# A change to a kernel

A Trainium2 kernel in raw Bass. Each change is traced through the code before it is run; then its result is given, and at the end why.

## The inputs

From the reference program:

~~~python
D_MODEL = 1024
BATCH = 1
SEQ = 512
DEPTH = 1
DEC_BATCH = 1
DEC_SEQ = 32
PAST_LEN = 512
CHUNK = 64
GLA_HEADS = 4
GLA_DV = D_MODEL // 2 // GLA_HEADS
GLA_DK = GLA_DV // 2
GLA_GATE_RANK = 16
GLA_TAU = 16.0
GLA_WIDTH = GLA_HEADS * GLA_DV
SWA_HEAD_DIM = 64
SWA_Q_HEADS = D_MODEL // 2 // SWA_HEAD_DIM
SWA_KV_HEADS = 2
SWA_GROUP = SWA_Q_HEADS // SWA_KV_HEADS
SWA_WIDTH = SWA_Q_HEADS * SWA_HEAD_DIM
WINDOW = 128
WINDOW_CHUNKS = WINDOW // CHUNK
MIX_WIDTH = GLA_WIDTH + SWA_WIDTH
N_GROUPS = 4
EXPERTS_PER_GROUP = 8
EXPERT_FF = 256
TOP_K_INNER = 2
DEEPNORM_ALPHA = (2.0 * DEPTH) ** 0.25
DEEPNORM_BETA = (8.0 * DEPTH) ** -0.25
LN_EPS = 1e-5
NEG_INF = -1e30
IN_SPLITS = (GLA_HEADS * GLA_DK, GLA_HEADS * GLA_DK, GLA_WIDTH, GLA_WIDTH, GLA_GATE_RANK,
             SWA_WIDTH, SWA_KV_HEADS * SWA_HEAD_DIM, SWA_KV_HEADS * SWA_HEAD_DIM)
IN_WIDTH = sum(IN_SPLITS)
kernel_name = "hymba_gla_swa_sink_hmoe_deepnorm_adaln_stream_step"
~~~

The reference program's inputs, by name, type and shape:

~~~text
x_prompt: float32 [1, 512, 1024]
x_sample: float32 [1, 32, 1024]
c_prompt: float32 [1, 1024]
c_sample: float32 [1, 1024]
state_gla: float32 [1, 1, 4, 64, 128]
cache_swa_k: float32 [1, 1, 128, 2, 64]
cache_swa_v: float32 [1, 1, 128, 2, 64]
ada_w: float32 [1, 1024, 6144]
ada_b: float32 [1, 6144]
w_in: float32 [1, 1024, 2320]
gla_a2_w: float32 [1, 16, 256]
gla_a2_b: float32 [1, 256]
gla_norm_w: float32 [1, 128]
swa_sinks: float32 [1, 8]
w_o: float32 [1, 1024, 1024]
ln1_g: float32 [1, 1024]
ln1_b: float32 [1, 1024]
router_g_w: float32 [1, 1024, 4]
router_g_b: float32 [1, 4]
router_e_w: float32 [1, 4, 1024, 8]
router_e_b: float32 [1, 4, 8]
moe_w_gate: float32 [1, 4, 8, 1024, 256]
moe_w_up: float32 [1, 4, 8, 1024, 256]
moe_w_down: float32 [1, 4, 8, 256, 1024]
ln2_g: float32 [1, 1024]
ln2_b: float32 [1, 1024]
~~~

## The kernel

This version passes the check below. Parts that the changes do not touch are left out, as marked.

~~~python
import concourse.bass as bass
from concourse import mybir
from contextlib import ExitStack
def hymba_stream_step(nc, x_prompt, x_sample, c_prompt, c_sample, state_gla, cache_swa_k, cache_swa_v,
                      ada_w, ada_b, w_in, gla_a2_w, gla_a2_b, gla_norm_w, swa_sinks, w_o, ln1_g, ln1_b,
                      router_g_w, router_g_b, router_e_w, router_e_b, moe_w_gate, moe_w_up, moe_w_down,
                      ln2_g, ln2_b,
                      y_prompt, y_sample, state_prompt, k_prompt, v_prompt, state_sample, k_sample, v_sample):
    f32, i32, bf16 = mybir.dt.float32, mybir.dt.int32, mybir.dt.bfloat16
    f32r = mybir.dt.float32r
    ALU = mybir.AluOpType
    ACT = mybir.ActivationFunctionType
    AX = mybir.AxisListType
    P = 128
    D = x_prompt.shape[2]
    KD = D // P
    LP, LS = x_prompt.shape[1], x_sample.shape[1]
    T = LP + LS
    NP = LP // P
    NT = NP + 1
    ROWS = [P] * NP + [LS]
    CH = 64
    NCH = LP // CH
    H, DK, DV = state_gla.shape[2:]
    HD = cache_swa_k.shape[4]
    NQ = swa_sinks.shape[1]
# ... lines 27 to 34 left out
    O_GQ, O_GK, O_GV, O_GR, O_GA = 0, H * DK, 2 * H * DK, 2 * H * DK + H * DV, 2 * H * DK + 2 * H * DV
    RANK = gla_a2_w.shape[1]
    O_SQ = O_GA + RANK
    O_SK = O_SQ + NQ * HD
    O_SV = O_SK + 2 * HD
    UC = 256
# ... lines 41 to 48 left out
    HALF = D // 2
    mod_d = nc.dram_tensor("mod_scratch", [2, 6 * D], f32).ap()
    h2_d = nc.dram_tensor("h2_scratch", [2 * T, HALF], f32).ap()
    yb_d = nc.dram_tensor("expert_rows", [4 * KSTEP, HALF], f32).ap()
    def cols(w, c, n):
        return w[:, c:c + n].rearrange("(k p) n -> p k n", p=P)
    NR = 6
    NR1 = NR - 1
    units = []
    NA1 = 2 * D // UC
    NA = 6 * D // UC
    LEAD = [0, 2, 1, 3]
    for p in LEAD:
        units += [("ada", 2 * p), ("ada", 2 * p + 1)]
    WIN_UNITS = ["gq", "gk", "sq0", "sq1", "kv", "gv0", "gv1", "gr0", "gr1"]
    for w in WIN_UNITS:
        units.append((w, 0))
    NA2 = 5 * D // UC
    for u in range(NA1, NA2):
        units.append(("ada", u))
# ... lines 69 to 75 stand in the diff
        def sb(name, shape, dt=f32):
            return ctx.enter_context(nc.sbuf_tensor(name, shape, dt))
        def sem(name):
            return ctx.enter_context(nc.semaphore(name))
        bank = [ctx.enter_context(nc.psum_tensor(f"bank{i}", [P, 512], f32)) for i in range(8)]
# ... lines 81 to 83 left out
        ring_r = place_r("ring_r", [P, NR, KD * UC])
        ring = sb("ring", [P, NR, KD * UC])
# ... lines 86 to 91 left out
        svt = sb("svt", [P, NT + 1, 2 * HD])
        skt = sb("skt", [P, 2, 2 * HD])
        S_r = place_r("S_r", [P, (NCH + 3) * 2 * DV])
        S = sb("S", [P, NCH + 3, 2, DV])
# ... lines 96 to 99 left out
        adab = sb("adab", [NA, UC])
# ... lines 101 to 108 left out
        nw = sb("nw", [P, DV])
# ... lines 110 to 118 left out
        before = sb("before", [P, P])
# ... lines 120 to 156 left out
        ed, gq, bc, eb, gk, ebn = (area_b(2 + i).rearrange("p (a t) -> p a t", a=2) for i in range(6))
        sqT = area_b(0, 2).rearrange("p (a t) -> p a t", a=4)
        mixS = sqT
        areaC_r = place_r("areaC_r", [P, 9 * D + 256])
# ... lines 161 to 167 stand in the diff
        grg = areaC[:, NT * 512:2 * NT * 512].rearrange("p (j n) -> p j n", j=NT)
        PT = areaC[:, 7 * D:9 * D].rearrange("p (h b q) -> p h b q", h=NQ, b=2)
        z = areaC[:, 5 * D:5 * D + NT * 256].rearrange("p (j n) -> p j n", j=NT)
        zt = areaC[:, 7 * D:7 * D + NT * 256].rearrange("p (j n) -> p j n", j=NT)
        h2Tt = areaC[:, 8 * D + UC:9 * D + UC].rearrange("p (k t) -> p k t", k=KD)
        ytmp = areaC[:, D:2 * D]
        ln1 = areaC[:, 2 * D:4 * D].rearrange("p (a n) -> p a n", a=2)
        LATE = (R - 2) * 3 * KD * UC - (KD * T + 8 * GW)
# ... lines 176 to 184 left out
        late_w = sb("late_w", [P, (R - 2) * 3 * KD * UC])
        xg = sb("xg", [P, 2, HALF])
        xT = sb("xT", [P, 2, 4, P])
        ye = sb("ye", [P, 2, HALF])
        rows_late = S[:, :, :, :].rearrange("p n a v -> p (n a v)")
        gtw = rows_late[:, 0:2 * HALF].rearrange("p (b n) -> p b n", b=2)
        yt = rows_late[:, 2 * HALF:3 * HALF]
        modS = [rows_late[:, 3 * HALF:3 * HALF + D], modrt[:, 0:D], modrt[:, D:2 * D]]
# ... lines 193 to 196 left out
        full = [sem(f"ring_full{i}") for i in range(NR)]
# ... lines 198 to 204 left out
        ada_ev, pe_sc, h_ready = sem("mod_evacuated"), sem("mod_transposed"), sem("h_ready")
        pe_t, t_ev = sem("proj_T_done"), sem("proj_T_evacuated")
        pe_z, z_ev, z_abs, z_ln, l_ready = sem("gate_psum"), sem("gate_evacuated"), sem("z_abs"), sem("z_ln"), sem("loga_ready")
        b_ready, e_ready, gla_ready = sem("b_ready"), sem("exps_ready"), sem("gla_operands_ready")
        pe_tok, tok_ev = sem("proj_tok_done"), sem("proj_tok_evacuated")
# ... lines 210 to 243 left out
        iw_h, iw_l = sem("proj_weights_high"), sem("proj_weights_low")
        s_gt1, s_gt2, s_mods = sem("gt1_rows"), sem("gt2_rows"), sem("mod_rows_sample")
        block = ctx.enter_context(nc.Block())
        def tok(j):
            return slice(P * j, P * j + ROWS[j])
        SUM_BANKS = [(0, 1), (2, 3), (4, 7), (5, 6), (0, 1)]
        def shift_of(k, b):
            return shsc[:, 2 * k + b:2 * k + b + 1]
# ... lines 252 to 258 stand in the diff
            return cols(ada_w[0, u % 2 * HALF:(u % 2 + 1) * HALF], u // 2 * 2 * UC, 2 * UC)
        def unit_src(kind, u):
            if kind == "ada":
                return [(None, ada_half(u))]
            if kind == "wo":
                half = D * 2
                if u < KD // 4:
                    return [(None, w_o[0, 2 * P * u:2 * P * (u + 1), :].rearrange("(k p) n -> p k n", p=P))]
                i0 = 2 * (u - KD // 4)
                return [(g, w_o[0, H * DV + g * 4 * HD + i0 * HD:H * DV + g * 4 * HD + (i0 + 2) * HD, :]
                         .rearrange("(k p) n -> p k n", p=HD)) for g in range(2)]
# ... lines 270 to 280 stand in the diff
        W3 = [moe_w_gate, moe_w_up, moe_w_down]
        SLOT_W = 3 * KD * UC
        def wslot(k):
# ... lines 284 to 286 left out
        def piece(k, r):
            return wslot(k)[:, r * KD * UC:(r + 1) * KD * UC]
        def expert_src(e, r):
            w = W3[r][0].rearrange("g e a b -> (g e) a b")
            w = w[e] if isinstance(e, int) else w[bass.ds(e, 1)].rearrange("o a b -> (o a) b")
            if r < 2:
                return w.rearrange("(h p k) n -> p h k n", h=2, p=P)
# ... lines 294 to 301 stand in the diff
            kind, u = units[n]
            if kind == "ada":
                return pe_mod, turn_of(u // 2) + 1
            if kind == "wo":
                return (wo_used, u + 1) if u < KD // 2 - 1 else (pe_y, NT)
            return LAST[kind]
        NPAIR1, NPAIR2, NPAIR = NA1 // 2, NA2 // 2, NA // 2
# ... lines 309 to 324 stand in the diff
            sp.dma_start(crow[0:KD, :], c_prompt[0, :].rearrange("(k p) -> k p", p=P)).then_inc(s_c, 16)
            sp.dma_start(crow[KD:2 * KD, :], c_sample[0, :].rearrange("(k p) -> k p", p=P)).then_inc(s_c, 16)
            sp.dma_start(adab[:, :], ada_b[0, :].rearrange("(u n) -> u n", n=UC)).then_inc(s_adab, 16)
            for n, (kind, u) in enumerate(units):
                if n == 2:
                    sp.dma_start(x_tok[:, 0:NP, :], x_prompt[0].rearrange("(j p) n -> p j n", p=P)).then_inc(s_x, 16)
                    sp.dma_start(x_tok[0:LS, NP, :], x_sample[0]).then_inc(s_x, 16)
                if n == number[("wo", 0)]:
                    sp.wait_ge(pe_tok, len(TOK))
                    for b in range(2):
                        sp.dma_start(gt2_tiles[0][b].rearrange("p (k n) -> p k n", k=KD // 2), ada_half(NA2 + b)).then_inc(s_gtw[0], 16)
                    sp.dma_start(x_tok[:, 0:NP, :], x_prompt[0].rearrange("(j p) n -> p j n", p=P)).then_inc(s_x, 16)
                    sp.dma_start(x_tok[0:LS, NP, :], x_sample[0]).then_inc(s_x, 16)
                if n == number[("gr0", 0)]:
                    sp.dma_start(rw[:, :, 0:NG], cols(router_g_w[0], 0, NG)).then_inc(s_misc2, 16)
                    for g in range(NG):
# ... lines 341 to 353 stand in the diff
                    else:
                        dst = slot_view(n, KD)
                    sp.dma_start(dst, src).then_inc(full[place(n)], 16)
# ... lines 357 to 363 stand in the diff
            for e, r in ORDER:
                k, n = e % R, e // R
                if e < 2:
                    p = 3 * e + r
# ... lines 368 to 374 stand in the diff
                elif r < 2:
                    sp.wait_ge(pe_gu[k], n)
                else:
                    sp.wait_ge(pe_dn[k], n)
                load(e, k, r)
            sp.wait_ge(ov_ready, 1)
            pairs = sp.value_load(ovi[0:1, 0:1], min_val=0, max_val=NOV // 2)
            for i in range(NOV // 2):
                with sp.If(pairs > i):
                    for b in (E + 2 * i, E + 2 * i + 1):
                        k = b % R
                        e = sp.value_load(ovi[0:1, b - E + 1:b - E + 2], min_val=0, max_val=E - 1)
                        sp.wait_ge(pe_gu[k], b // R)
                        load(e, k, 0)
                        load(e, k, 1)
                        sp.wait_ge(pe_dn[k], b // R)
                        load(e, k, 2)
            for a in range(2):
                sp.wait_ge(s_sc[a], pairs * 16 + 16 * (E // 2))
            rows2 = yb_d.rearrange("(k t h) n -> t k (h n)", k=2, h=2)
            for j in range(NT):
                sp.dma_start(ring[0:ROWS[j], j, :].rearrange("p (k n) -> p k n", k=2),
                             rows2[P * j:P * j + ROWS[j], :, :]).then_inc(s_fin[j], 16)
            for j in range(NT):
                sp.wait_ge(f_o, j + 1)
                dst = y_prompt[0, P * j:P * (j + 1), :] if j < NP else y_sample[0]
                sp.dma_start(dst, x_tok[0:ROWS[j], j, :]).then_inc(s_out, 16)
            sp.wait_ge(s_out, 16 * NT)
        NCONST, NSLOT = 24, 30
        @block.gpsimd
        def _(pool):
# ... lines 406 to 445 left out
            pool.wait_ge(tok_ev, NT)
            pool.dma_start(k_prompt[0, 0].rearrange("t h d -> t (h d)"), skt[:, 0, :]).then_inc(s_kv, 16)
            pool.dma_start(v_prompt[0, 0].rearrange("t h d -> t (h d)"), svt[:, NP - 1, :]).then_inc(s_kv, 16)
# ... lines 449 to 458 left out
            for dst, n in ((state_prompt, NCH), (state_sample, NCH + 2)):
                pool.dma_start(dst[0, 0].rearrange("(a h) k v -> (h k) a v", a=2), S[:, n, :, :]).then_inc(s_kv, 16)
# ... lines 461 to 467 left out
            def store_mod(c, n, staged):
                for t in range(4):
                    dst = mod_d[:, c * D:(c + n) * D].rearrange("b (p t c) -> b p t c", t=4, c=P)[:, :, t, :]
                    pool.dma_start(dst, staged[32 * t:32 * t + 2, :].rearrange("b (p c) -> b p c", c=P)).then_inc(s_mod, 16)
            pool.wait_ge(ada_ev, NPAIR1 + 2)
# ... lines 473 to 475 left out
            pool.wait_ge(ada_ev, NPAIR2)
# ... lines 477 to 494 left out
            for b in range(2):
                for h in range(2):
                    c = 5 * D + h * HALF
                    pool.dma_start(gtw[h * C:(h + 1) * C, b, :], mod_d[b:b + 1, c:c + HALF].to_broadcast([C, HALF])).then_inc(s_gt2, 16)
# ... lines 499 to 531 left out
        def _(act):
# ... lines 533 to 540 left out
            act.dma_start(wga[:, :, :], cols(w_in[0], O_GA, RANK)).then_inc(s_misc, 16)
            act.dma_start(a2w[:, :], gla_a2_w[0]).then_inc(s_misc, 16)
            act.dma_start(a2b[:, :], gla_a2_b.to_broadcast([P, H * DK])).then_inc(s_misc, 16)
            act.dma_start(nw[:, :], gla_norm_w.to_broadcast([P, DV])).then_inc(s_misc, 16)
            act.dma_start(sinks[:, :], swa_sinks.to_broadcast([P, NQ])).then_inc(s_misc, 16)
            act.dma_start(kc[:, :], cache_swa_k[0, 0].rearrange("t h d -> t (h d)")).then_inc(s_kc, 16)
            act.dma_start(svt[:, NP, :], cache_swa_v[0, 0].rearrange("t h d -> t (h d)")).then_inc(s_misc, 16)
            act.dma_start(S[:, NCH + 1, :, :], state_gla[0, 0].rearrange("(a h) k v -> (h k) a v", a=2)).then_inc(s_misc, 16)
            for q in range(2 * NT):
                j, half = q // 2, q % 2
                act.wait_ge(pe_xt, q + 1)
                r = ROWS[j]
                act.activation(hT[:, 4 * half:4 * half + 4, tok(j)],
                               bank[1 + q % 2][:, 0:4 * r].rearrange("p (k t) -> p k t", k=4), ACT.Copy).then_inc(xt_ev, 1)
            dests = [gaT] + [gq[:, 0], gq[:, 1], gk[:, 0], gk[:, 1]] + [sqT[:, i] for i in range(4)] + [skT]
            def evac_t(tb):
                act.wait_ge(pe_t, tb + 1)
# ... lines 558 to 562 left out
                act.activation(d[0:m, 0:c], bank[1 + tb % 2][0:m, 0:c], ACT.Copy, scale=s).then_inc(t_ev, 1)
                act.activation(d[0:m, off:off + T - c], bank[5 + tb % 2][0:m, 0:T - c], ACT.Copy, scale=s).then_inc(t_ev, 1)
            act.wait_ge(s_misc, 16 * 7)
            act.activation(wga_r[:, 0, :, :], wga[:, :, :], ACT.Copy).then_inc(ga_high, 1)
            for k in range(KD):
                act.wait_ge(sc_ready, k // 4 + 1)
                act.wait_ge(xt_ev, 2 * NT)
                act.activation(hH[:, k, 0:LP], hT[:, k, 0:LP], ACT.Identity, scale=scale_of(k, 0), bias=shift_of(k, 0))
                act.activation(hH[:, k, LP:T], hT[:, k, LP:T], ACT.Identity, scale=scale_of(k, 1), bias=shift_of(k, 1)).then_inc(h_high, 1)
# ... lines 572 to 580 stand in the diff
                evac_t(tb)
            high_unit(2)
            evac_t(3)
# ... lines 584 to 587 left out
            high_unit(3)
            evac_t(5)
            evac_t(6)
            high_unit(4)
# ... lines 592 to 597 left out
            high_unit(5)
            evac_t(9)
            act.wait_ge(pe_t, 11)
            act.activation(skT[:, LP:LP + WIN], bank[1][:, 0:WIN], ACT.Copy).then_inc(t_ev, 1)
            def win(j):
                return (P, KW) if j == 0 else (0, KW) if j < NP else (0, WIN + LS)
# ... lines 604 to 613 left out
            def evac_pt(j):
                r = ROWS[j]
                nb = 1 if j == 0 else 2
                for f in range(4):
# ... lines 618 to 620 left out
                    src = bank[5 + f % 2][:, 0:2 * nb * r].rearrange("p (h b q) -> p h b q", h=2, b=nb)
                    if j < NP:
                        act.activation(PT[:, 2 * f:2 * f + 2, 0:nb, 0:r], src, ACT.Copy).then_inc(pt_ev, 1)
                    else:
                        link(act.activation(PT[:, 2 * f:2 * f + 2, 0, 0:r], src[:, :, 0, :], ACT.Copy))
                        act.activation(PT[0:LS, 2 * f:2 * f + 2, 1, 0:r], src[0:LS, :, 1, :], ACT.Copy).then_inc(pt_ev, 1)
            def evac_pv(j):
# ... lines 628 to 634 stand in the diff
                if j < NT:
# ... lines 636 to 644 stand in the diff
                if j >= 2:
                    act.wait_ge(pe_u, j - 1)
                act.activation(kdT[0:ROWS[j], j % 2, :], bank[0][0:ROWS[j], 0:2 * P], ACT.Copy).then_inc(kd_ev, 1)
            def mix_stats(j):
# ... lines 649 to 653 left out
                for par in range(2):
                    act.activation(o4[:, :, par, :], bank[3 + par][0:r, 0:2 * DV].rearrange("p (a v) -> p a v", a=2),
                                   ACT.Copy).then_inc(o_ev, 1)
                act.wait_ge(o_ev, 2 * (j + 1))
                for h in range(H):
                    link(act.activation(gex[0:r, j % 2, h * DV:(h + 1) * DV], osb[0:r, j % 2, h * DV:(h + 1) * DV], ACT.Square,
                                        accum_out=small[0:r, 8 * (j % 2) + h:8 * (j % 2) + h + 1]))
                ss = small[0:r, 8 * (j % 2):8 * (j % 2) + H]
                act.activation(ss, ss, ACT.Sqrt, scale=1.0 / DV, bias=epst[0:r, 0:1]).then_inc(o_sq, 1)
            def evac_og(j):
                act.wait_ge(pe_og, j + 1)
                act.activation(mixT[:, 0:4, tok(j)], bank[5][:, 0:4 * ROWS[j]].rearrange("p (k t) -> p k t", k=4),
                               ACT.Copy).then_inc(mg_ev, 1)
# ... lines 667 to 675 left out
            def evac_h2(j):
# ... lines 677 to 679 left out
                for half in range(2):
                    act.wait_ge(pe_ht, 2 * j + half + 1)
                    if half == 0:
                        act.wait_ge(pe_rt, j)
                    act.activation(h2Tt[:, 4 * half:4 * half + 4, 0:r],
                                   bank[5 + half][:, 0:4 * r].rearrange("p (k t) -> p k t", k=4), ACT.Copy).then_inc(ht_ev, 1)
            def evac_gt2(i):
                act.wait_ge(pe_mod, NPAIR2 + i + 1)
                act.activation(gt2st[:, i * P:(i + 1) * P], bank[(6, 3)[i]][0:98, 0:P], ACT.Copy).then_inc(gt2_ev, 1)
            def scale_x(j):
                r = ROWS[j]
                x = x_tok[0:r, j, :]
                act.activation(x, x, ACT.Copy, scale=ALPHA).then_inc(x_al, 1)
# ... lines 693 to 705 left out
            def silu(a, w, used):
                act.wait_ge(*used)
                act.activation(sgl[:, a, :], bank[2 + a][:, 0:P], ACT.Silu).then_inc(sg_done, 1)
            def evac_hT(a, w):
                act.wait_ge(pe_hT, w)
                act.activation(hT2[:, a, :], bank[4][:, 0:P], ACT.Copy).then_inc(hT_ev, 1)
# ... lines 712 to 732 left out
        def _(pe):
# ... lines 734 to 739 left out
            def wait_unit(n):
                pe.wait_ge(full[place(n)], full_count(n))
            def ada(p, bk):
# ... lines 743 to 762 left out
            for q in range(2 * NT):
                j, half = q // 2, q % 2
# ... lines 765 to 771 left out
            for i in range(1, NPAIR1):
                if i >= 2:
                    pe.wait_ge(ada_ev, i - 1)
                ada(LEAD[i], 3 + i % 2)
                if i % 2 == 1:
                    pe.wait_ge(ada_ev, i + 1)
# ... lines 778 to 780 left out
            PARTS = ((0, 0), (0, 1), (1, 0))
            hHL = (hH, hL)
            def unit_parts(q):
                return wH[q % 2].rearrange("p (k n) -> p k n", k=KD), ring_r[:, place(NA1 + q), :].rearrange("p (k n) -> p k n", k=KD)
            def proj_t(tb, w, cs):
# ... lines 786 to 788 left out
                for bk, ts in ((1, slice(0, t_cut(tb))), (5, slice(t_cut(tb), T))):
                    for ph, pw in PARTS:
                        for k in range(KD):
                            if tb == 0 and bk == 1:
                                if ph + pw == 0:
                                    pe.wait_ge(h_high, k + 1)
                                elif pw == 1:
# ... lines 796 to 798 left out
                            mm = pe.matmul(bank[bk + tb % 2][0:m, 0:ts.stop - ts.start], w[pw][:, k, cs], hHL[ph][:, k, ts],
                                           start=(ph + pw == 0 and k == 0), stop=(ph == 1 and k == KD - 1))
                return mm
            pe.wait_ge(s_misc, 16 * 7)
            proj_t(0, (wga_r[:, 0, :, :], wga_r[:, 1, :, :]), slice(0, RANK)).then_inc(pe_t, 1)
            tb = 1
            for q, kind in enumerate(("gq", "gk")):
                pe.wait_ge(iw_l, q + 1)
                for b in range(2):
                    proj_t(tb, unit_parts(q), slice(b * P, (b + 1) * P)).then_inc(pe_t, 1)
                    tb += 1
                if kind == "gq":
                    pe.wait_ge(t_ev, 2)
                    for j in range(NT):
                        if j >= 2:
                            pe.wait_ge(z_ev, j - 1)
                        pe.matmul(bank[7 if j % 2 == 0 else 0][0:ROWS[j], 0:H * DK], gaT[:, tok(j)], a2w[:, :],
                                  start=True, stop=True).then_inc(pe_z, 1)
            pe.wait_ge(l_ready, 1)
            for j in range(NT):
                r = ROWS[j]
                pe.wait_ge(z_ev, 5 + j - 1 if j >= 1 else 5)
                for half in range(2):
                    mm = pe.matmul(bank[7 if j % 2 == 0 else 0][:, half * r:(half + 1) * r], z[0:r, j, half * P:(half + 1) * P],
                                   tri[0:r, 0:r], start=True, stop=True)
                mm.then_inc(pe_z, 1)
            for q in (2, 3):
                pe.wait_ge(iw_l, q + 1)
                for b in range(2):
                    proj_t(tb, unit_parts(q), slice(b * P, (b + 1) * P)).then_inc(pe_t, 1)
                    tb += 1
            pe.wait_ge(iw_l, 5)
            proj_t(tb, unit_parts(4), slice(0, 2 * HD)).then_inc(pe_t, 1)
# ... lines 832 to 856 stand in the diff
                n = k1 - k0
                for par in range(2):
                    f = 4 * j + 2 * g + par
                    if f >= 2:
                        pe.wait_ge(s_ev, f - 1)
                    q0 = par * HD
                    for a in range(2):
                        mm = pe.matmul(bank[1 + par][0:r, a * KW:a * KW + n], sqT[q0:q0 + HD, 2 * g + a, tok(j)],
                                       skT[q0:q0 + HD, k0:k1], start=True, stop=True)
                    mm.then_inc(pe_qk, 1)
            def key_blocks(j):
                return [(0, P)] if j == 0 else [(0, P), (P, P)] if j < NP else [(0, P), (P, LS)]
# ... lines 869 to 880 left out
            def pv(j):
# ... lines 882 to 885 left out
                tiles = [0] if j == 0 else [j - 1, j] if j < NP else [NP, NP + 1]
                for i in range(4):
                    for g in range(2):
                        for b, (kb, kn) in enumerate(key_blocks(j)):
                            mm = pe.matmul(bank[7][g * HD:(g + 1) * HD, i * r:(i + 1) * r], svt[0:kn, tiles[b], g * HD:(g + 1) * HD],
# ... lines 891 to 910 left out
            for j in range(NT + 1):
                if j < NT:
                    r = ROWS[j]
                    pe.wait_ge(kd_ev, j) if j >= 1 else pe.wait_ge(z_ev, 10)
                    for half in range(2):
                        mm = pe.transpose(bank[0][0:r, half * P:(half + 1) * P], ed[:, half, tok(j)], ident[:, :])
                    mm.then_inc(pe_kd, 1)
# ... lines 918 to 924 stand in the diff
                        r0 = c * CH
                        r1 = r0 + min(CH, ROWS[i])
                        for h in range(H):
                            mm = pe.matmul(bank[6 + c][(h % 2) * DK:(h % 2 + 1) * DK, (h // 2) * DV:(h // 2 + 1) * DV],
                                           kdT[r0:r1, i % 2, h * DK:(h + 1) * DK], gv[r0:r1, i, h * DV:(h + 1) * DV],
                                           start=True, stop=True)
# ... lines 931 to 937 stand in the diff
                if j >= 1:
                    pe.wait_ge(a_ev, j)
                for par in range(2):
                    q0 = par * DK
                    for a in range(2):
                        for up in range(2):
                            ks, qs = (ebn, eb) if up == 0 else (bc, gq)
                            mm = pe.matmul(bank[1 + par][0:r, (2 * up + a) * P:(2 * up + a) * P + r],
                                           ks[q0:q0 + DK, a, tok(j)], qs[q0:q0 + DK, a, tok(j)], start=True, stop=True)
                mm.then_inc(pe_a, 1)
            def gla_out(j):
# ... lines 949 to 953 left out
                else:
                    pe.wait_ge(ada_ev, NPAIR1 + 3)
                for par in range(2):
                    for a in range(2):
                        h = 2 * a + par
                        out = bank[3 + par][:, a * DV:(a + 1) * DV]
                        pe.matmul(out[0:r, :], At[0:r, j % 2, h, 0:r], gv[0:r, j, h * DV:(h + 1) * DV], start=True, stop=False)
                        for c in range(2 if j < NP else 1):
                            n = 2 * j + c if j < NP else NCH + 1
                            c0, cn = c * CH, min(CH, r)
                            mm = pe.matmul(out[c0:c0 + cn, :], eb[par * DK:(par + 1) * DK, a, P * j + c0:P * j + c0 + cn],
# ... lines 965 to 1001 left out
            for j in range(NT + 3):
# ... lines 1003 to 1008 left out
                if j in ADA_GLA:
                    if j >= 2:
                        pe.wait_ge(ada_ev, ADA_GLA[j])
# ... lines 1012 to 1153 left out
        def _(dve):
# ... lines 1155 to 1171 left out
            def mod_evac(p, bk):
# ... lines 1173 to 1175 left out
                ev.then_inc(ada_ev, 1)
            for i in range(2):
# ... lines 1178 to 1184 left out
                if i == 0:
                    dve.wait_ge(ga_high, 1)
                    dve.tensor_tensor(wga_r[:, 1, :, :], wga[:, :, :], wga_r[:, 0, :, :].bitcast(f32), ALU.subtract).then_inc(h_low, 1)
                dve.wait_ge(xt_ev, 2 * NT)
                for k in range(4 * i, 4 * i + 4):
                    dve.wait_ge(h_high, k + 1)
                    for b, cs in ((0, slice(0, LP)), (1, slice(LP, T))):
                        dve.tensor_scalar(hT[:, k, cs], hT[:, k, cs], scale_of(k, b), shift_of(k, b), ALU.mult, ALU.add).then_inc(h_ready, 1)
                    dve.wait_ge(h_ready, 2 * (k + 1))
# ... lines 1194 to 1200 stand in the diff
            for j in range(NT):
                r = ROWS[j]
                dve.wait_ge(pe_z, j + 1)
                dve.tensor_tensor(z[0:r, j, :], bank[7 if j % 2 == 0 else 0][0:r, 0:H * DK], a2b[0:r, :], ALU.add).then_inc(z_ev, 1)
            low_unit(2)
# ... lines 1206 to 1208 left out
            dve.scalar_tensor_tensor(z, z, 0.0, zt, ALU.min, ALU.subtract).then_inc(l_ready, 1)
            for j in range(NT):
                r = ROWS[j]
                dve.wait_ge(pe_z, NT + j + 1)
                dve.tensor_copy(bc[:, :, tok(j)], bank[7 if j % 2 == 0 else 0][:, 0:2 * r].rearrange("p (a t) -> p a t", a=2)).then_inc(z_ev, 1)
            low_unit(3)
            dve.wait_ge(z_ev, 2 * NT)
            for a in range(2):
                bp = bc[:, a, 0:LP].rearrange("p (n t) -> p n t", t=CH)
                link(dve.tensor_tensor(ed[:, a, 0:LP].rearrange("p (n t) -> p n t", t=CH),
                                       bcast(bp[:, :, CH - 1:CH], [P, NCH, CH]), bp, ALU.subtract))
                dve.tensor_tensor(ed[:, a, LP:T], bcast(bc[:, a, T - 1:T], [P, LS]), bc[:, a, LP:T], ALU.subtract).then_inc(b_ready, 1)
            low_unit(4)
# ... lines 1222 to 1226 left out
            link(dve.tensor_tensor(bc, gk, eb, ALU.mult))
            link(dve.tensor_tensor(eb, gq, eb, ALU.mult))
            link(dve.tensor_tensor(gq, gq, ebn, ALU.mult))
            link(dve.tensor_tensor(ebn, gk, ebn, ALU.mult))
            dve.tensor_tensor(ed, gk, ed, ALU.mult).then_inc(gla_ready, 1)
            def evac_tok(m):
                kind, j = TOK[m]
                r = ROWS[j]
                dve.wait_ge(pe_tok, m + 1)
                src = bank[3 + m % 2]
                if kind == "kv":
# ... lines 1238 to 1253 stand in the diff
            def stats_of(j):
                return (small[0:ROWS[j], 16 + 32 * (j % 2) + 8 * i:24 + 32 * (j % 2) + 8 * i] for i in range(4))
            def key_window(j):
                return (P, KW) if j == 0 else (0, KW) if j < NP else (0, WIN + LS)
            def scores(j, g):
# ... lines 1259 to 1264 left out
                for par in range(2):
                    dve.wait_ge(pe_qk, 4 * j + 2 * g + par + 1)
                    h0 = 4 * par + 2 * g
                    dve.scalar_tensor_tensor(sc[0:r, h0:h0 + 2, 0:n],
                                             bank[1 + par][0:r, :].rearrange("p (a n) -> p a n", a=2)[:, :, 0:n],
                                             HD ** -0.5, biasH[0:r, h0:h0 + 2, w0:w1], ALU.mult, ALU.add).then_inc(s_ev, 1)
            def maxima(j):
# ... lines 1272 to 1277 left out
                link(dve.tensor_tensor(es, sinks[0:r, :], mx, ALU.subtract))
                dve.tensor_scalar(nm, mx, -1.0, None, ALU.mult).then_inc(m_ready, 1)
            def normalise(j):
                r = ROWS[j]
                n = P if j == 0 else KW if j < NP else WIN + LS
                mx, nm, rsum, es = stats_of(j)
                sc = Ssc[j % 2][0:r, :, 0:n]
                dve.wait_ge(p_exp, (NQ + 1) * (j + 1))
# ... lines 1286 to 1292 stand in the diff
                fill(j, 0)
                if j < NT:
                    scores(j, 1)
                if j >= 1:
                    normalise(j - 1)
                fill(j, 1)
                if j < NT:
# ... lines 1300 to 1307 stand in the diff
                r = ROWS[j]
                gr = grg[0:r, j, :]
                dve.wait_ge(gates, j + 1)
                gr3 = gr.rearrange("p (h v) -> p h v", h=H)
                link(dve.tensor_tensor(gr3, gr3, bcast(nw[0:r, :].unsqueeze(1), [r, H, DV]), ALU.mult))
                dve.wait_ge(pe_u, j + 1)
                for c in range(2 if j < NP else 1):
                    n = 2 * j + c
                    s0, s1 = (n, n + 1) if j < NP else (NCH + 1, NCH + 2)
                    for a in range(2):
                        last = dve.scalar_tensor_tensor(S[:, s1, a, :], S[:, s0, a, :], gend[:, a, n:n + 1],
                                                        bank[6 + c][:, a * DV:(a + 1) * DV], ALU.mult, ALU.add)
                        if a == 0 or c == 0 and j < NP:
# ... lines 1321 to 1324 left out
            def mask(j):
# ... lines 1326 to 1329 left out
                for par in range(2):
                    a4 = At[0:r, j % 2, :, 0:r].rearrange("p (a b) t -> p a b t", b=2)[:, :, par, :]
                    for up, mk in ((0, tri), (1, tup)):
                        src = bank[1 + par][0:r, 2 * up * P:2 * (up + 1) * P].rearrange("p (a t) -> p a t", a=2)[:, :, 0:r]
                        last = dve.copy_predicated(a4, bcast(mk[0:r, 0:r].bitcast(i32).unsqueeze(1), [r, 2, r]), src)
# ... lines 1335 to 1337 left out
            def gated(j):
# ... lines 1339 to 1347 left out
                dve.tensor_tensor(og[0:r, :], o, grg[0:r, j, :], ALU.mult).then_inc(og_ready, 1)
# ... lines 1349 to 1374 left out
            def residual(j):
# ... lines 1376 to 1381 left out
                if j < NP:
                    for half in range(2):
                        c = slice(512 * half, 512 * (half + 1))
                        dve.tensor_tensor(ytmp[0:r, c], bank[1 + 2 * (j % 2) + half][0:r, :], md[0][0:r, c], ALU.mult).then_inc(y_ev, 1)
                    dve.wait_ge(y_ev, 2 * (j + 1))
                else:
# ... lines 1388 to 1390 left out
                    dve.wait_ge(y_ev, 2 * NP + 4)
# ... lines 1392 to 1440 left out
            dve.tensor_tensor(rs[:, 5, :], rs[:, 4, :], rs[:, 3, :], ALU.subtract).then_inc(r_ex0, 1)
# ... lines 1442 to 1489 left out
            for kind in range(2):
                dve.tensor_copy(wsl[:, kind, :], bank[5 + kind][:, 0:NBLK]).then_inc(wsl_ready, 1)
# ... lines 1492 to 1593 left out
~~~

## The check

Each version is built for the chip and then run in the instruction-level simulator with its race detector on. The run must end, and the outputs must be finite and agree with the reference within bounds. A version can fail by a data race, a semaphore race, a deadlock, NaN or inf, wrong values, a read of memory that it has not written, or a refusal by the build. The simulator fills memory that was never written with NaN and refuses most reads of bytes that still belong to an earlier tile.

## Change 1, to the kernel above

~~~diff
--- before.py
+++ after.py
@@ -69,7 +69,13 @@
     for u in range(KD // 2):
         units.append(("wo", u))
     N0 = len(units)
-    FREE = N0 % NR1
+    NTURN = NA1 + len(WIN_UNITS)
+    TURN = [3, 4, 2, 0, 1]
+    PLACE = [n % NR1 if n < NTURN else TURN[(n - NTURN) % NR1] for n in range(N0 + 1)]
+    FREE = PLACE[N0]
+    def former(n):
+        m = [m for m in range(n) if PLACE[m] == PLACE[n]]
+        return m[-1] if m else None
     number = {u: n for n, u in enumerate(units)}
     ctx = ExitStack()
     with ctx:
@@ -161,7 +167,7 @@
         areaC = early_sb("areaC", [P, 9 * D + 256])
         gv = areaC[:, 0:NT * H * DV].rearrange("p (j n) -> p j n", j=NT)
         wga_r = areaC_r[:, 9 * D:9 * D + 2 * KD * RANK].rearrange("p (i k n) -> p i k n", i=2, k=KD)
-        wH = [ring_r[:, NR - 1, :], S_r[:, 2 * DV:2 * DV + KD * UC]]
+        wH = [ring_r[:, NR - 1, :], S_r[:, 2 * DV:2 * DV + KD * UC], ring_r[:, 2, :]]
         gt2w = areaA[:, :, :].rearrange("p k t -> p (k t)")[:, 4 * T:4 * T + KD * UC]
         gt2_tiles = [[ring[:, NR - 1, :], gt2w], [ring[:, FREE, :], gt2w]]
         gt2st = areaC[0:98, 8 * D:8 * D + UC]
@@ -252,7 +258,7 @@
         def scale_of(k, b):
             return shsc[:, 2 * (KD + k) + b:2 * (KD + k) + b + 1]
         def place(n):
-            return n % NR1 if n < N0 else n % NR
+            return PLACE[n]
         def slot(n):
             return ring[:, place(n), :]
         def ada_half(u):
@@ -270,11 +276,14 @@
             if kind in ("sq0", "sq1"):
                 a = O_SQ + (0 if kind == "sq0" else 2 * HD)
                 return [(2 * i + g, cols(w_in[0], a + g * 4 * HD + i * HD, HD)) for i in range(2) for g in range(2)]
-            c = {"gq": O_GQ, "gk": O_GK, "kv": O_SK, "gv0": O_GV, "gv1": O_GV + UC, "gr0": O_GR, "gr1": O_GR + UC}[kind]
+            if kind in ("gv0", "gv1", "gr0", "gr1"):
+                h = int(kind[-1])
+                return [(None, cols(w_in[0, h * HALF:(h + 1) * HALF], O_GV if kind[1] == "v" else O_GR, 2 * UC))]
+            c = {"gq": O_GQ, "gk": O_GK, "kv": O_SK}[kind]
             return [(None, cols(w_in[0], c, UC))]
         NDMA = [len(unit_src(*u)) for u in units]
         def full_count(n):
-            return sum(16 * NDMA[m] for m in range(n % NR1, n + 1, NR1))
+            return sum(16 * NDMA[m] for m in range(n + 1) if PLACE[m] == PLACE[n])
         FULL0 = [0] * NR
         for n in range(N0):
             FULL0[place(n)] += 16 * NDMA[n]
@@ -294,8 +303,8 @@
             return w.rearrange("(f p) n -> p f n", p=P)
         def slot_view(n, kd):
             return slot(n).rearrange("p (k n) -> p k n", k=kd)
-        LAST = {"gq": (pe_t, 3), "gk": (pe_t, 5), "sq0": (pe_t, 7), "sq1": (pe_t, 9), "kv": (pe_tok, NT),
-                "gv0": (pe_tok, 2 * NT), "gv1": (pe_tok, 3 * NT), "gr0": (pe_tok, 4 * NT), "gr1": (pe_tok, 5 * NT)}
+        LAST = {"gq": (pe_t, 3), "gk": (pe_t, 5), "sq0": (pe_t, 7), "sq1": (pe_t, 9), "kv": (pe_tok, 3 * NT),
+                "gv0": (pe_tok, 2 * NT), "gv1": (pe_tok, 2 * NT), "gr0": (pe_tok, 3 * NT), "gr1": (pe_tok, 3 * NT)}
         def turn_of(p):
             return LEAD.index(p) if p < len(LEAD) else p
         def freed(n):
@@ -309,16 +318,18 @@
         ADA_STATE = {0: NPAIR1, 1: NPAIR1 + 1, 2: NPAIR1 + 2}
         ADA_GLA = {0: NPAIR1 + 3, 2: NPAIR1 + 4, 4: NPAIR1 + 5}
         assert ADA_GLA[4] == NPAIR2 - 1 and NPAIR - NPAIR2 == 2
-        TOK = [(kind, j) for kind in ("kv", "gv0", "gv1", "gr0", "gr1") for j in range(NT)]
+        TOK = [("kv", j) for j in range(NT)] + [(kind, j) for kind in ("gv", "gr") for j in range(NT)]
+        PIECES = [(m, half) for m in range(NT, 3 * NT) for half in range(2)]
         def t_cut(tb):
             return LP if tb == 9 else T // 2
-        SPLIT_AT = {-1: 6, 1: 7, 2: 8}
+        SPLIT_AT = {-1: (6, 7), 2: (8,)}
+        HIGH = {5: (1, (pe_t, 9)), 6: (0, (pe_tok, NT)), 7: (2, (pe_tok, NT)), 8: (0, (pe_tok, 2 * NT))}
         places = [(j, f) for j in range(NT + 1) for f in range(4) if (j, f) not in ((0, 2), (0, 3), (NT, 0), (NT, 1))]
-        TOK_AT = dict(zip(places, range(NT, len(TOK))))
+        TOK_AT = dict(zip(places, PIECES))
         def at(base, step, i):
             return base if i is None else i * step + base
         SPARE = {FREE: NPAIR, NR - 1: NPAIR2 + 1}
-        FIRST = [(1, 2), (1, 1), (0, 0), (0, 1), (0, 2), (2, 0), (1, 0), (2, 1), (2, 2)]
+        FIRST = [(1, 2), (0, 2), (0, 0), (0, 1), (1, 0), (2, 0), (1, 1), (2, 1), (2, 2)]
         ORDER = FIRST + [(e, r) for e in range(3, E) for r in range(3)]
         @block.sync
         def _(sp):
@@ -341,13 +352,13 @@
                         sp.dma_start(rw[:, :, NG + g * NE:NG + (g + 1) * NE], cols(router_e_w[0, g], 0, NE)).then_inc(s_misc2, 16)
                     sp.dma_start(rb[:, 0:NG], router_g_b.to_broadcast([P, NG])).then_inc(s_misc2, 16)
                     sp.dma_start(rb[:, NG:NG + E], router_e_b.rearrange("o g e -> o (g e)").to_broadcast([P, E])).then_inc(s_misc2, 16)
-                if n >= NR1:
-                    sp.wait_ge(*freed(n - NR1))
+                if former(n) is not None:
+                    sp.wait_ge(*freed(former(n)))
                 for g, src in unit_src(kind, u):
                     if kind == "wo":
                         v = slot_view(n, 2)
                         dst = v if g is None else v[g * HD:(g + 1) * HD, :, :]
-                    elif kind == "ada":
+                    elif kind in ("ada", "gv0", "gv1", "gr0", "gr1"):
                         dst = slot_view(n, KD // 2)
                     elif kind in ("sq0", "sq1"):
                         dst = slot_view(n, KD)[:, :, g * HD:(g + 1) * HD]
@@ -357,7 +368,7 @@
             def load(e, k, r):
                 dst = piece(k, r).rearrange("p (h k n) -> p h k n", h=2, k=4) if r < 2 else piece(k, r).rearrange("p (f n) -> p f n", f=NF)
                 sp.dma_start(dst, expert_src(e, r)).then_inc(w_gu[k] if r < 2 else w_dn[k], 16)
-            sp.wait_ge(*freed(N0 - NR1))
+            sp.wait_ge(*freed(former(N0)))
             sp.dma_start(gt2_tiles[1][0].rearrange("p (k n) -> p k n", k=KD // 2), ada_half(NA2 + 2)).then_inc(s_gtw[1], 16)
             sp.wait_ge(pe_mod, NPAIR2 + 1)
             sp.dma_start(gt2_tiles[1][1].rearrange("p (k n) -> p k n", k=KD // 2), ada_half(NA2 + 3)).then_inc(s_gtw[1], 16)
@@ -368,7 +379,7 @@
                     if p in SPARE:
                         sp.wait_ge(pe_mod, SPARE[p])
                     else:
-                        sp.wait_ge(*freed([m for m in range(N0) if m % NR1 == p][-1]))
+                        sp.wait_ge(*freed([m for m in range(N0) if PLACE[m] == p][-1]))
                 elif e < R:
                     if r == 0:
                         sp.wait_ge(*((pe_y, NT), (h2_ready, NP), (h2_ready, NT))[e - 2])
@@ -572,9 +583,10 @@
             def high_unit(q):
                 n = NA1 + q
                 act.wait_ge(full[place(n)], full_count(n))
-                if q >= 2:
-                    act.wait_ge(*freed(n - 2))
-                act.activation(wH[q % 2], slot(n), ACT.Copy).then_inc(iw_h, 1)
+                tile, used = HIGH.get(q, (q % 2, freed(n - 2) if q >= 2 else None))
+                if used is not None:
+                    act.wait_ge(*used)
+                act.activation(wH[tile], slot(n), ACT.Copy).then_inc(iw_h, 1)
             high_unit(0)
             high_unit(1)
             for tb in range(3):
@@ -628,7 +640,8 @@
                 act.wait_ge(pe_pv, j + 1)
                 act.activation(mixS[:, :, tok(j)], bank[7][:, 0:4 * ROWS[j]].rearrange("p (k t) -> p k t", k=4),
                                ACT.Copy).then_inc(pv_ev, 1)
-            high_unit(SPLIT_AT[-1])
+            for q in SPLIT_AT[-1]:
+                high_unit(q)
             for j in range(NT + 1):
                 if j >= 1:
                     evac_pt(j - 1)
@@ -636,9 +649,9 @@
                     probs(j)
                 if j >= 1:
                     evac_pv(j - 1)
-                if j in SPLIT_AT:
-                    high_unit(SPLIT_AT[j])
-            act.wait_ge(tok_ev, 25)
+                for q in SPLIT_AT.get(j, ()):
+                    high_unit(q)
+            act.wait_ge(tok_ev, len(TOK))
             for j in range(NT):
                 act.activation(grg[0:ROWS[j], j, :], grg[0:ROWS[j], j, :], ACT.Silu).then_inc(gates, 1)
                 act.wait_ge(pe_kd, j + 1)
@@ -832,25 +845,40 @@
             pe.wait_ge(s_kc, 16)
             pe.wait_ge(t_ev, 18)
             pe.transpose(bank[1][:, 0:WIN], kc[:, :], ident[:, :]).then_inc(pe_t, 1)
-            def proj_tok(m):
-                kind, j = TOK[m]
-                q = 4 + m // NT
-                pe.wait_ge(iw_l, q + 1)
-                w = unit_parts(q)
-                r = ROWS[j]
-                c0 = 0 if kind != "kv" or j >= NP - 1 else 2 * HD
+            def proj_kv(m):
+                pe.wait_ge(iw_l, 5)
+                w = unit_parts(4)
+                r = ROWS[m]
                 if m >= 2:
                     pe.wait_ge(tok_ev, m - 1)
                 for ph, pw in PARTS:
                     for k in range(KD):
-                        mm = pe.matmul(bank[3 + m % 2][0:r, 0:UC - c0], hHL[ph][:, k, tok(j)], w[pw][:, k, c0:UC],
+                        mm = pe.matmul(bank[3 + m % 2][0:r, 0:UC], hHL[ph][:, k, tok(m)], w[pw][:, k, :],
                                        start=(ph + pw == 0 and k == 0), stop=(ph == 1 and k == KD - 1))
                 mm.then_inc(pe_tok, 1)
+            def wide_parts(q):
+                return (wH[HIGH[q][0]].rearrange("p (k n) -> p k n", k=KD // 2),
+                        ring_r[:, place(NA1 + q), :].rearrange("p (k n) -> p k n", k=KD // 2))
+            def proj_wide(m, half):
+                kind, j = TOK[m]
+                q = (5 if kind == "gv" else 7) + half
+                pe.wait_ge(iw_l, q + 1)
+                w = wide_parts(q)
+                r = ROWS[j]
+                if half == 0:
+                    pe.wait_ge(tok_ev, m - 1)
+                for ph, pw in PARTS:
+                    for k in range(KD // 2):
+                        mm = pe.matmul(bank[3 + m % 2][0:r, :], hHL[ph][:, half * KD // 2 + k, tok(j)], w[pw][:, k, :],
+                                       start=(half == 0 and ph + pw == 0 and k == 0),
+                                       stop=(half == 1 and ph == 1 and k == KD // 2 - 1))
+                if half == 1:
+                    mm.then_inc(pe_tok, 1)
             def fill(j, f):
                 if (j, f) in TOK_AT:
-                    proj_tok(TOK_AT[(j, f)])
+                    proj_wide(*TOK_AT[(j, f)])
             for m in range(NT):
-                proj_tok(m)
+                proj_kv(m)
             def qk(j, g):
                 r = ROWS[j]
                 k0, k1 = (0, P) if j == 0 else (P * (j - 1), P * (j + 1)) if j < NP else (LP, LP + WIN + LS)
@@ -918,7 +946,7 @@
                 if j >= 1:
                     i = j - 1
                     pe.wait_ge(kd_ev, i + 1)
-                    pe.wait_ge(tok_ev, 15)
+                    pe.wait_ge(tok_ev, 2 * NT)
                     if i >= 1:
                         pe.wait_ge(u_ev, i)
                     for c in range(2 if i < NP else 1):
@@ -931,7 +959,7 @@
                     mm.then_inc(pe_u, 1)
                 if j in ADA_STATE:
                     p = ADA_STATE[j]
-                    pe.wait_ge(tok_ev, 25) if j < 2 else pe.wait_ge(ada_ev, p - 1)
+                    pe.wait_ge(tok_ev, len(TOK)) if j < 2 else pe.wait_ge(ada_ev, p - 1)
                     ada(p, 3 + p % 2)
             def gla_scores(j):
                 r = ROWS[j]
@@ -1194,7 +1222,8 @@
                     dve.tensor_tensor(hL[:, k, :], hT[:, k, :], hH[:, k, :].bitcast(f32), ALU.subtract).then_inc(h_low, 1)
             def low_unit(q):
                 dve.wait_ge(iw_h, q + 1)
-                dve.tensor_tensor(ring_r[:, place(NA1 + q), :], slot(NA1 + q), wH[q % 2].bitcast(f32), ALU.subtract).then_inc(iw_l, 1)
+                tile = HIGH[q][0] if q in HIGH else q % 2
+                dve.tensor_tensor(ring_r[:, place(NA1 + q), :], slot(NA1 + q), wH[tile].bitcast(f32), ALU.subtract).then_inc(iw_l, 1)
             low_unit(0)
             low_unit(1)
             dve.wait_ge(s_misc, 16 * 7)
@@ -1238,16 +1267,13 @@
                     i = NP + 1 if j == NP else j
                     if j >= NP - 1:
                         link(dve.tensor_copy(skt[0:r, j - NP + 1, :], src[0:r, 0:2 * HD]))
-                        dve.tensor_copy(svt[0:r, i, :], src[0:r, 2 * HD:4 * HD]).then_inc(tok_ev, 1)
-                    else:
-                        dve.tensor_copy(svt[0:r, i, :], src[0:r, 0:2 * HD]).then_inc(tok_ev, 1)
+                    dve.tensor_copy(svt[0:r, i, :], src[0:r, 2 * HD:4 * HD]).then_inc(tok_ev, 1)
                 else:
-                    dst = gv if kind in ("gv0", "gv1") else grg
-                    c = UC * int(kind[-1])
-                    dve.tensor_copy(dst[0:r, j, c:c + UC], src[0:r, 0:UC]).then_inc(tok_ev, 1)
+                    dst = gv if kind == "gv" else grg
+                    dve.tensor_copy(dst[0:r, j, :], src[0:r, :]).then_inc(tok_ev, 1)
             def fill(j, f):
-                if (j, f) in TOK_AT:
-                    evac_tok(TOK_AT[(j, f)])
+                if (j, f) in TOK_AT and TOK_AT[(j, f)][1] == 1:
+                    evac_tok(TOK_AT[(j, f)][0])
             low_unit(5)
             for m in range(NT):
                 evac_tok(m)
@@ -1286,7 +1312,8 @@
                 link(dve.tensor_tensor(rsum, rsum, es, ALU.add))
                 link(dve.reciprocal(rsum, rsum))
                 dve.tensor_tensor(sc, sc, bcast(rsum.unsqueeze(2), [r, NQ, n]), ALU.mult).then_inc(p_ready, 1)
-            low_unit(SPLIT_AT[-1])
+            for q in SPLIT_AT[-1]:
+                low_unit(q)
             for j in range(NT + 1):
                 if j < NT:
                     scores(j, 0)
@@ -1300,8 +1327,8 @@
                     maxima(j)
                 fill(j, 2)
                 fill(j, 3)
-                if j in SPLIT_AT:
-                    low_unit(SPLIT_AT[j])
+                for q in SPLIT_AT.get(j, ()):
+                    low_unit(q)
             for j in range(NT):
                 if j in ADA_STATE:
                     mod_evac(ADA_STATE[j], 3 + ADA_STATE[j] % 2)
~~~

### Trace

**Step 1. Hunks in order.**
- PLACE, FREE and former() set the ring slots.
- wH gains `ring_r[:, 2, :]` as a third tile.
- place() reads the table.
- unit_src loads gv/gr units as 512 rows by 512 columns, and full_count counts by PLACE.
- LAST has new pe_tok totals.
- TOK, PIECES, SPLIT_AT, HIGH, TOK_AT and FIRST are new or altered.
- SP waits on freed(former(n)), and gv/gr destinations use four k blocks.
- The FREE load and the first expert loads wait by PLACE.
- high_unit takes its tile and wait from HIGH; ACT loops over SPLIT_AT and waits for tok_ev len(TOK).
- PE has proj_kv and proj_wide in banks 3/4, and fill takes a piece.
- State waits become tok_ev 2*NT and len(TOK).
- low_unit picks its tile from HIGH.
- evac_tok copies 512 columns, and DVE fill evacuates on half 1.
- DVE loops over SPLIT_AT.

**Step 2. Slot table.** KD=8, NT=5, NA1=8 and NA2=20. Units are n=0..7 ada, 8..16 projections, 17..28 ada and 29..32 wo, so N0=33 and NTURN=17. Projection places are gq 3, gk 4, sq0 0, sq1 1, kv 2, gv0 3, gv1 4, gr0 0, gr1 1. From 17 the places run 3,4,2,0,1 repeatedly. Thus wo0..3 (29..32) take 2,0,1,3, and PLACE[33]=4=FREE. The table has 34 entries, and the printed calls need no more.

**Step 3. Can a load overwrite a unit in use?** n=13 waits for gq (pe_t 3), 14 for gk (5), 15 for sq0 (7) and 16 for sq1 (9). n=17 (place 3) has former 13, hence pe_tok 10; 18 has former 14, also 10. n=19 (place 2) has former 12, kv, now pe_tok 15; 20 and 21 wait for 15. n=22 (place 3) has former 17, ada unit 8, pair 4, pe_mod 5. n=32 has former 27, pair 9, pe_mod 10. Each `freed(former(n))` names the last unit of that slot. full_count sums every DMA on that place, including sq0's four; no later load joins the count before the earlier unit is freed.

**Step 4. Third tile.** Slot 2 holds kv's low part until proj_kv ends. ACT writes gr0's high part there under `7: (2, (pe_tok, NT))`. DVE's in-place kv write reaches PE through iw_l 5, and PE's last kv read reaches ACT through pe_tok 5. DVE reads the tile in low_unit(7) after iw_h 8; PE reads it after iw_l 8. Could n=19's DMA land first? It waits for pe_tok 15, after every gr product. The LAST entry for kv closes this.

**Step 5. Other high tiles.** Tile 1 was sq1's: q=5 waits for pe_t 9. Tile 0 was kv's: q=6 waits for pe_tok 5. q=8 reuses tile 0 after pe_tok 10, when gv1 in it is finished. Tile 1 covers S[1..8], since 256+2048=2304 columns end at S[8]; the cached state S[9] lies outside. The first state writes follow pe_u 1, whose matmuls wait for `tok_ev, 2 * NT`, after gv0's last read. The first gt2 tile is slot 5, and its load waits for pe_tok len(TOK)=15.

**Step 6. Shapes.** gv0 takes w_in rows 0..511 and gv1 rows 512..1023, arranged [128, 4, 512]. The slot's 2048 elements are viewed as four blocks of 512. proj_wide indexes h at `half * KD // 2 + k`, that is 0..3 and 4..7, matching those rows. Output [r, 512] fp32 fills 2048 bytes, exactly one bank, which the Trainium skill's PSUM page allows per matmul. kv produces 256 columns, and `src[0:r, 2 * HD:4 * HD]` takes 128..255, the V part.

**Step 7. Open accumulation across two pieces.** start is set only at half 0, first part, k=0; stop is at half 1, last. Per the Trainium skill's PSUM page, a first_mm clears the bits only of its own bank and quadrants. Between the halves the printed score, PV and ACT-read banks are 1, 2, 5, 6 and 7. The next m uses the other of banks 3/4, and the PIECES order closes one m before opening the next. The sum therefore survives the interval on the printed lines. For m, `tok_ev, m - 1` makes m-2 evacuated before start; m=5 needs 4, m=7 needs 6 and m=14 needs 13.

**Step 8. Schedule.** There are 24-4=20 places and 20 pieces. m=5 sits at (0,0),(0,1); m=6 at (1,0),(1,1); m=9 at (2,2),(2,3); m=10 at (3,0),(3,1); m=14 at (5,2),(5,3). DVE evacuates at the second place of each. Does moving unit 7 before the loop, behind unit 6, form a cycle? ACT needs pe_tok 5 and slots 4 and 0 loaded; those loads need only pe_t 5 and 7. PE's kv products need iw_l 5 and DVE's kv evacuations, which follow low_unit(5), fed by ACT's earlier high_unit(5). No printed edge returns.

**Step 9. Unit 8.** ACT and DVE reach it after j=2. ACT needs pe_tok 10, given by m=9 at (2,3); that needs tok_ev 8, m=7's evacuation at (1,3). PE first needs iw_l 9 at (3,1). The PE loop's exact order is left out, but the former version gated unit 8 at the same place, (2,3), so the fill dependency has not moved. DVE's low_unit calls remain 5, 6, 7, 8, matching the cumulative iw_h and iw_l counts.

**Step 10. Totals.** pe_tok and tok_ev end at 15, not 25. Printed waits on 25 and 15 are changed to 15 and 10; the pool's tok_ev 5 still means kv. Any such wait in left-out lines cannot be checked. gv rows are complete at 10, and ACT gates at 15.

**Step 11. Tail of the ring.** The second gt2 load enters slot 4 after unit 28 (pe_mod 10), then pe_mod 12 releases p=4. Piece 5 waits for pe_mod 11; p=2,0,1 wait on wo_used 1,2,3; p=3 on pe_y 5. FIRST follows that order and places (1,1), p=4, after (2,0). SP's awaited events need no later expert load, as far as printed.

**Step 12. Weighing.** No printed fault remains. The riskiest access is ACT's write to slot 2, closed by `(pe_tok, NT)` before it and `"kv": (pe_tok, 3 * NT)` after it. Residual risk is a stale count or ring use in left-out lines. The forecast is a pass.

Verdict before the run: it passes the check (chance of passing: 86 in 100).

### Result

The version passed the check. It also gave the right result on a Trainium2 chip.

## Why change 1 passed

A near version failed with a data race:

~~~text
RaceCondition: Single-core race (core 0)
READ(ring_r) without proper synchronization with prior op WRITE(ring) that updates ring_full2 to 64, but this READ only waited on ring_full2 >= 48. The prior op is SDMA packets on HWDGE queue of SP (qSPDynamicHW) engines 0,1,2,3,4,5,6,7,8,9,10,11,12,13,14,15 (#37 on engine 0).
Prior Instruction I-104 :  SP DMACopy wait:S[proj_tok_done]>=5 out=[dt.float32@ring_set+4096:[[12288, 128], [512, 4], [1, 512]]] in=[dt.float32@in_ada_w_dram_set+2560:[[6144, 128], [786432, 4], [1, 512]]] queue=qSPDynamicHW mode=Copy oob_is_err=True cce_op=AluOpType.bypass single_packet=False ant_dge_precooked=True  update:S[ring_full2]+=16
[cut]
~~~

From that version to this one:

~~~diff
--- before.py
+++ after.py
@@ -304,5 +304,5 @@
         def slot_view(n, kd):
             return slot(n).rearrange("p (k n) -> p k n", k=kd)
-        LAST = {"gq": (pe_t, 3), "gk": (pe_t, 5), "sq0": (pe_t, 7), "sq1": (pe_t, 9), "kv": (pe_tok, NT),
+        LAST = {"gq": (pe_t, 3), "gk": (pe_t, 5), "sq0": (pe_t, 7), "sq1": (pe_t, 9), "kv": (pe_tok, 3 * NT),
                 "gv0": (pe_tok, 2 * NT), "gv1": (pe_tok, 2 * NT), "gr0": (pe_tok, 3 * NT), "gr1": (pe_tok, 3 * NT)}
         def turn_of(p):
~~~

The easiest place to break is ring slot 2. `wH` gains `ring_r[:, 2, :]`, and `7: (2, (pe_tok, NT))` lets ACT park gr0's high part there once kv is done. The slot therefore has a second tenant that the load chain sees only through `LAST`. Its next load is the ada unit whose source starts at `u // 2 * 2 * UC` = 2560. `"kv": (pe_tok, 3 * NT)` holds that load until pe_tok 15, after every gr product.

In the near version the entry was `(pe_tok, NT)`. The message shows that DMA waiting for `S[proj_tok_done]>=5`, writing at `ring_set+4096` (slot 2 × 2048 elements) and raising ring_full2 to 64. The READ(ring_r) had waited only for 48, the count through kv's own load. The message is cut before it names the reader. SP issues this DMA after the loads of units 17 and 18, which wait for pe_tok 10; m=9 gives that only after tok_ev 8, which DVE reaches after `low_unit(7)`, so DVE's subtract is already past. The readers left on the printed lines are PE's gr0 matmuls, and nothing printed in the near version kept the DMA behind them.

The rule comes from the code: `freed(former(n))` must cover the last reader of the slot's bytes, not only the last reader of the unit loaded there. The message confirms it. The chip run gave the right result here; the near version on a chip is not run.

The trace in hindsight. The forecast was right. Step 4 decided it: it asked whether the next load could land on gr0's high part and closed that with kv's LAST entry, the one line in which the near version differs. Recounted: slot 2 takes 16 per load from two ada units, kv and then the next ada unit, so 48 stands for kv and 64 for the racing load; there are 20 places for 20 pieces, and the TOK total is 15. Steps 9, 10 and 11 left doubts over unprinted lines (PE loop order, other waits on the token counts, expert loads); the pass settles them for the checker, and the chip run gave the right result. Step 7's claim that the open accumulation survives rested on printed banks, and the result agrees.

To carry over. When a ring slot is lent as scratch after its loaded unit is done, check that the next DMA into the slot waits for the last reader of the scratch, and that the semaphore value in the release table was raised to match.
